# A change to a kernel

A Trainium2 kernel in Tile. Each change is traced through the code before it is run; then its result is given, and at the end why.

## The inputs

From the reference program:

~~~python
D_MODEL = 2048
BATCH = 1
SEQ = 256
DEPTH = 1
DEC_BATCH = 8
DEC_SEQ = 1
PAST_LEN = 2048
PAGE_SIZE = 128
N_META = 16
D_SSM = D_MODEL // 2
SSM_GROUP = 16
N_SSM_GROUPS = D_SSM // SSM_GROUP
SSM_STATE = 64
HEAD_DIM = 64
N_HEADS = (D_MODEL - D_SSM) // HEAD_DIM
N_KV_HEADS = 4
Q_PER_KV = N_HEADS // N_KV_HEADS
D_ATTN = N_HEADS * HEAD_DIM
D_KV = N_KV_HEADS * HEAD_DIM
D_IN = D_SSM + D_ATTN + 2 * D_KV
WINDOW = 128
BLOCK = 128
ROPE_THETA = 10000.0
D_FF = 5632
CONV_W = 3
EPS = 1e-6
NEG = -1e30
kernel_name = "hymba_s5_swa_convffn_step"
_first_inputs = setup_inputs
_narrow_inputs = setup_inputs
~~~

The reference program's inputs, by name, type and shape:

~~~text
x_prompt: float32 [1, 256, 2048]
x_sample: float32 [8, 1, 2048]
cache_k: float32 [1, 8, 128, 4, 64]
cache_v: float32 [1, 8, 128, 4, 64]
state_ssm_re: float32 [1, 8, 64, 64]
state_ssm_im: float32 [1, 8, 64, 64]
state_conv: float32 [1, 8, 2, 11264]
meta_tokens: float32 [16, 2048]
norm_mix_g: float32 [1, 2048]
w_in: float32 [1, 2048, 2560]
q_norm_g: float32 [1, 64]
k_norm_g: float32 [1, 64]
attn_sinks: float32 [1, 16]
lam_re: float32 [1, 64, 64]
lam_im: float32 [1, 64, 64]
log_dt: float32 [1, 64]
ssm_b_re: float32 [1, 64, 64, 16]
ssm_b_im: float32 [1, 64, 64, 16]
ssm_c_re: float32 [1, 64, 16, 64]
ssm_c_im: float32 [1, 64, 16, 64]
ssm_d: float32 [1, 64, 16]
w_glu: float32 [1, 1024, 1024]
b_glu: float32 [1, 1024]
ssm_out_g: float32 [1, 1024]
attn_out_g: float32 [1, 1024]
w_out: float32 [1, 2048, 2048]
norm_ffn_g: float32 [1, 2048]
w_up: float32 [1, 2048, 11264]
conv_w: float32 [1, 3, 11264]
conv_b: float32 [1, 11264]
w_down: float32 [1, 5632, 2048]
~~~

## The kernel

This version passes the check below. Parts that the changes do not touch are left out, as marked.

~~~python
import math
from contextlib import ExitStack, nullcontext
import numpy as np
import concourse.bass as bass
import concourse.tile as tile
from concourse import mybir
from concourse.masks import make_identity
F32 = mybir.dt.float32
FR = mybir.dt.float32r
BF = mybir.dt.bfloat16
I32 = mybir.dt.int32
AF = mybir.ActivationFunctionType
OP = mybir.AluOpType
AX = mybir.AxisListType
PSUM = bass.MemoryType.PSUM
# ... lines 16 to 18 left out
NS = 8
T = NPT + NS
# ... lines 21 to 23 left out
CH = 4
NCH = NPT // CH
UC = NS + NCH + NS
SC_ = NCH + NS
PAST = 2048
EPS = 1e-6
NEG = -1e30
MAGIC = 12582912.0
TWO_PI = 6.283185
C1 = 6.28125
C2 = 0.0019350051879882812
C3 = 2 * math.pi - 6.28125 - 0.0019350051879882812
def rope_tables():
    half = 32
    inv = (10000.0 ** (-np.arange(half) * 2.0 / 64)).astype(np.float32)
    pos = np.concatenate([np.arange(NPT), np.full(NS, PAST)]).astype(np.float32)
    ang = (pos[:, None] * inv[None, :]).astype(np.float32).astype(np.float64)
    c = np.cos(ang).T.astype(np.float32)
    s = np.sin(ang).T.astype(np.float32)
# ... lines 43 to 49 stand in the diff
for _a, _d in VLEN.items():
    _o = 0
    for _n, _l in _d.items():
        VOFF[_n] = (_a, _o, _l)
        _o += _l
def body(ctx, tc, I, O, dbg=None):
    nc = tc.nc
    dbg = dbg or {}
    V, A, G, PE = nc.vector, nc.scalar, nc.gpsimd, nc.tensor
    def tt(o, a, b, op, eng=V):
        return eng.tensor_tensor(o, a, b, op=op)
    def add(o, a, b, eng=V):
        return tt(o, a, b, OP.add, eng)
    def sub(o, a, b, eng=V):
        return tt(o, a, b, OP.subtract, eng)
    def mul(o, a, b, eng=V):
        return tt(o, a, b, OP.mult, eng)
    const = ctx.enter_context(tc.tile_pool(name="const", bufs=1))
    keep = ctx.enter_context(tc.tile_pool(name="keep", bufs=1))
    wpool = ctx.enter_context(tc.tile_pool(name="wpool", bufs=3))
    small = ctx.enter_context(tc.tile_pool(name="small", bufs=2))
    dram = ctx.enter_context(tc.tile_pool(name="dram", bufs=1, space=bass.MemoryType.DRAM))
    order = ctx.enter_context(ExitStack())
    order.enter_context(tc.manual_schedule(engines={PE.engine}))
    def pool(st, name, side="left", bufs=1, **kw):
        if "space" not in kw:
            kw["side"] = side
        return st.enter_context(tc.tile_pool(name=name, bufs=bufs, reuse_waits="tile", **kw))
    vt = {}
    def vload(p, a, eng, tag=None):
        vt[a] = p.tile([128, sum(VLEN[a].values())], F32, name=a, tag=tag or a)
        eng.dma_start(vt[a], I[a])
# ... lines 82 to 98 left out
    ident = const.tile([128, 128], F32)
    make_identity(nc, ident)
# ... lines 101 to 104 left out
    A.copy(cvec[:, 0:1], cvec[:, 0:1])
    V.memset(cvec[:, 1:2], math.pi / 2)
    identb = ap.tile([128, 128], BF, name="identb")
    G.tensor_copy(identb, ident)
    mf = stp.tile([128, 256], F32, name="mf")
    maskb = {}
    for nm in ("A", "B"):
        G.memset(mf, 0.0)
        lo, hi = (0, 16) if nm == "A" else (0, 128)
        keys2 = slice(hi, hi + 128)
        lag = 16 if nm == "A" else 128
        G.affine_select(out=mf[:, lo:hi], in_=mf[:, lo:hi], pattern=[[1, hi]], compare_op=OP.is_ge, fill=NEG,
                        base=127 - lag, channel_multiplier=-1)
        G.affine_select(out=mf[:, keys2], in_=mf[:, keys2], pattern=[[-1, 128]], compare_op=OP.is_ge, fill=NEG,
                        base=0, channel_multiplier=1)
        mb = ap.tile([128, 256], BF, name=f"mask{nm}")
        G.tensor_copy(mb, mf)
        maskb[nm] = mb
    maskM = ap.tile([2, 16, 16], F32, name="maskM")
    G.memset(maskM, 0.0)
    G.affine_select(out=maskM, in_=maskM, pattern=[[0, 16], [-1, 16]], compare_op=OP.is_ge, fill=NEG,
# ... lines 126 to 130 left out
    acc = pool(ps_ctx, "acc", bufs=2, space=PSUM)
    big = pool(ps_ctx, "big", bufs=2, space=PSUM)
    one = pool(ps_ctx, "one", space=PSUM)
    msc = pool(ps_ctx, "msc", space=PSUM)
    def rsqrt(dst, v, n, w):
        t = small.tile([128, 64], F32, name="rq_t")[:n, :w]
# ... lines 137 to 145 left out
    def row_rstd(sqs, n, width, dst, ps):
        ch = (0, 128, n - 128)
        vs = small.tile([128, 3], F32, name="rs_v")
        for i, c in enumerate(ch):
            for k, sq in enumerate(sqs):
                PE.matmul(ps[:, 500 + i:501 + i], sq[:, c:c + 128], ones[:, 0:1], start=k == 0, stop=k == len(sqs) - 1)
        rs = small.tile([128, 3], F32, name="rs_r")
        dg = small.tile([128, 3, 128], F32, name="dg", bufs=1)
        with tc.high_priority():
            V.tensor_scalar(vs, ps[:, 500:503], 1.0 / width, EPS, op0=OP.mult, op1=OP.add)
            rsqrt(rs, vs, 128, 3)
            gate[0] = mul(dg, ident[:, None, :].to_broadcast([128, 3, 128]), rs[:, :, None].to_broadcast([128, 3, 128])).ins
        yield
        PE.matmul(ps[:, 0:384], ones, dg.rearrange("p a b -> p (a b)"), start=True, stop=True)
        A.copy(dst[:, :256], ps[:, :256])
        A.copy(dst[:, 256:], ps[:, 640 - n:384])
# ... lines 162 to 165 left out
    def wload(wv, k0, nk, c0, width):
        w = wpool.tile([128, 1024 // width, width], F32, name="w", tag="w", bufs=3)
        nc.sync.dma_start(w[:, :nk, :], wv[:, k0:k0 + nk, c0:c0 + width])
        return w
    def wsplit(w, nk, width):
        wh = wpool.tile([128, 1024 // width, width], FR, name="wh", tag="wh", bufs=2)
        wl = wpool.tile([128, 1024 // width, width], FR, name="wl", tag="wl", bufs=2)
        with tc.high_priority():
            A.copy(wh[:, :nk, :], w[:, :nk, :])
            sub(wl[:, :nk, :], w[:, :nk, :], wh[:, :nk, :].bitcast(F32))
# ... lines 176 to 185 left out
    def mm3(ps, wh, wl, xh, xl, st, sp):
        PE.matmul(ps, wh, xh, start=st, stop=False)
        PE.matmul(ps, wh, xl, start=False, stop=False)
        PE.matmul(ps, wl, xh, start=False, stop=sp)
    def project(wv, kts, c0, xh, xl, cols, evac, pool=None, width=128, tag="acc", step=8, hold=False):
# ... lines 191 to 198 left out
        def steps():
            ps = [(pool or acc).tile([128, 512], F32, name=f"acc{m}", tag=tag) for m in range(nm)]
            for b, (b0, b1) in enumerate(zip(b0s, ends)):
                ks = kts[b0:b1]
                wh, wl = wget(base + b)
                for m in range(nm):
                    for j, (_, xk) in enumerate(ks):
                        c = slice(m * 128, (m + 1) * 128)
# ... lines 207 to 264 left out
    def prm_small():
        lr, li, ld = vsl("lam_re"), vsl("lam_im"), vsl("log_dt")
# ... lines 267 to 299 left out
        rnd(kk, th, 1.0 / (2 * math.pi))
        for c in (C1, C2, C3):
            V.scalar_tensor_tensor(th, kk, -c, th, op0=OP.mult, op1=OP.add)
        V.tensor_scalar(f, th, 1.0 / (2 * math.pi), 0.5, op0=OP.mult, op1=OP.min)
        V.tensor_scalar(f, f, -0.5, None, op0=OP.max)
        fa, sn, cs = new(), new(), new()
        A.activation(sn, f, AF.Sin, scale=TWO_PI)
        A.activation(fa, f, AF.Abs)
        A.activation(cs, fa, AF.Sin, scale=-TWO_PI, bias=cvec[:, 1:2])
        yield
        pv.update(mag=mag, f=f, cs=cs, sn=sn, new=new, rnd=rnd, lr=lr, li=li)
        yield
    def prm_tables():
# ... lines 313 to 316 left out
        V.tensor_scalar(f2, f, float(CH), None, op0=OP.mult)
        rnd(u1, f2)
        sub(f2, f2, u1)
        V.tensor_scalar(fx, f2, 16.0, None, op0=OP.mult)
        rnd(u1, fx)
        sub(fx, fx, u1)
        io = pp.tile([128, 16], F32, name="io")
        G.iota(io, pattern=[[1, 16]], base=0, channel_multiplier=0, allow_small_or_imprecise_dtypes=True)
        tmp = pp.tile([128, 32, 16], F32, name="tmp")
        yield
        for (src, n, dst) in ((f2, 16, t0), (fx, 5, t1)):
            V.tensor_scalar(u1, src, 3072.0, 3072.0, op0=OP.add, op1=OP.subtract)
            sub(u2, src, u1)
            iob = io[:, None, :n].to_broadcast([128, 32, n])
            mul(dst, u1[:, :, None].to_broadcast([128, 32, n]), iob)
            rnd(tmp[:, :, :n], dst)
            yield
            sub(dst, dst, tmp[:, :, :n])
            mul(tmp[:, :, :n], u2[:, :, None].to_broadcast([128, 32, n]), iob)
            add(dst, dst, tmp[:, :, :n])
            yield
        for h in range(0, 32, 8):
            r8 = slice(h, h + 8)
            sn8, cs8 = snT[:, r8], csT[:, r8]
            add(sn8.rearrange("p r (a b) -> p r a b", b=16), t1[:, r8, :, None].to_broadcast([128, 8, 5, 16]),
                t0[:, r8, None, :].to_broadcast([128, 8, 5, 16]))
            rnd(cs8, sn8)
            sub(sn8, sn8, cs8)
            G.memset(sn8[:, :, NCH:SC_], 0.0)
            yield
        ar, ai = PW[:, 0, :, 0], PW[:, 1, :, 0]
        mag, cs, sn, lr, li = (pv[k] for k in ("mag", "cs", "sn", "lr", "li"))
# ... lines 349 to 352 left out
        mul(ar, mag, cs)
        mul(ai, mag, sn)
        for k, (a, b) in enumerate(((0, 0), (0, 1), (1, 1))):
            mul(u1, PW[:, 0, :, a], PW[:, 0, :, b])
            mul(u2, PW[:, 1, :, a], PW[:, 1, :, b])
            sub(PW[:, 0, :, k + 1], u1, u2)
            mul(u1, PW[:, 0, :, a], PW[:, 1, :, b])
            mul(u2, PW[:, 1, :, a], PW[:, 0, :, b])
            add(PW[:, 1, :, k + 1], u1, u2)
            yield
        V.tensor_scalar(am1, ar, 1.0, None, op0=OP.subtract)
# ... lines 364 to 373 left out
        sub(u1, u1, u2)
        mul(ci, u1, den)
        yield
    def prm_trig():
        for h in range(0, 32, 8):
            r8 = slice(h, h + 8)
# ... lines 380 to 384 left out
    def prm_maps():
        w1 = pq.tile([128, 8, 4, 16], F32, name="w1")
        w2 = pq.tile([128, 8, 4, 16], F32, name="w2")
        ar, ai = PW[:, 0, :, 0], PW[:, 1, :, 0]
        w18, w28 = (w.rearrange("p a b c -> p (a b c)")[:, :256].rearrange("p (r b) -> p r b", b=8) for w in (w1, w2))
        for o, (x, y), f in ((0, (0, 1), sub), (1, (1, 0), add)):
# ... lines 391 to 395 left out
        for h in range(0, 32, 8):
            r_ = slice(h, h + 8)
            Br, Bi = BB[:, r_, 0, 3, :], BB[:, r_, 1, 3, :]
            c, d = (crci[:, k, r_, None].to_broadcast([128, 8, 16]) for k in range(2))
            x, y = w1[:, :, 0], w2[:, :, 0]
            mul(x, br[:, r_], c)
            mul(y, bi[:, r_], d)
            sub(Br, x, y)
            yield
            mul(x, bi[:, r_], c)
            mul(y, br[:, r_], d)
            add(Bi, x, y)
            yield
            pr, pi = (PW[:, k, r_, 2::-1][:, :, :, None].to_broadcast([128, 8, 3, 16]) for k in range(2))
            Rb, Ib = (z[:, :, None, :].to_broadcast([128, 8, 3, 16]) for z in (Br, Bi))
            x, y = w1[:, :, 0:3], w2[:, :, 0:3]
            mul(x, Rb, pr)
            mul(y, Ib, pi)
            yield
            sub(BB[:, r_, 0, 0:3, :], x, y)
            mul(x, Ib, pr)
            yield
            mul(y, Rb, pi)
# ... lines 419 to 443 stand in the diff
    sq = stp.tile([128, 4, T], F32, name="sq")
    sq2 = pp.tile([128, 2, T], F32, name="sq2")
    w_in = I["w_in"].rearrange("(k p) n -> p k n", p=128)
    kts16 = [(k, k) for k in range(16)]
    kvb = [big.tile([128, 2, 512], F32, name=f"kvb{m}", tag="big") for m in range(2)]
    kv_ps = [kvb[m // 2][:, m % 2, :T] for m in range(4)]
    NF = 6
    chunks = ((0, 2), (2, 2), (4, 4), (8, 4), (12, 4))
    kw = {}
    def kv_loads(to):
        for b in range(2 * len(kw), min(to, 16), 2):
            for k, m in chunks:
                if k == b:
                    nc.sync.dma_start(xT[:, k:k + m, :], I["x_t"][:, k:k + m, :])
            kw[b] = wload(w_in, b, 2, 2048, 512)
            if b == 0:
                vload(pp, "vec1", nc.scalar)
# ... lines 461 to 468 left out
    def x_parts(k, m):
        ch = slice(k, k + m)
        A.copy(xh[:, ch, :], xs[:, ch, :])
        sub(xl[:, ch, :], xs[:, ch, :], xh[:, ch, :].bitcast(F32))
    for k, m in chunks:
        kv_loads(k + 2)
        for j in range(k, k + m):
            g = vcol("norm_mix_g", j)
# ... lines 477 to 482 left out
        for b in range(k, k + m, 2):
            kv_loads(b + 6)
            wp = wsplit(kw[b], 2, 512) if k >= NF else None
            for j in range(2):
                for f in range(4):
                    cc = slice(f * 128, (f + 1) * 128)
                    if k < NF:
                        PE.matmul(kv_ps[f], kw[b][:, j, cc], xs[:, b + j, :], start=b + j == 0, stop=False)
# ... lines 491 to 496 left out
        if k < NF:
            x_parts(k, m)
        x_sums(k, m)
    rs1 = row_rstd([sq2[:, 0], sq2[:, 1]], T, D, rsb, one.tile([128, 512], F32, name="rps", tag="one"))
    qg = pool(qg_ctx, "qg")
    vload(qg, "vec3", nc.sync)
    vload(const, "vec2", nc.sync)
    nc.sync.dma_start(Vc0, I["cache_v"][0:4].rearrange("b k d -> k b d"))
    st_ctx.close()
    ssm_ctx = ExitStack()
    sp = pool(ssm_ctx, "ssm", "right")
    SO = sp.tile([128, 2, 9, 32], F32, name="SO")
    csT = sp.tile([128, 32, 80], F32, name="csT")
    snT = sp.tile([128, 32, 80], F32, name="snT")
    PW = sp.tile([128, 2, 32, 4], F32, name="PW")
    crci = sp.tile([128, 2, 32], F32, name="crci")
# ... lines 513 to 519 stand in the diff
    G.tensor_copy(sdp, vsl("ssm_d"))
    h0T = vsl("h0").rearrange("p (i r b) -> p i r b", i=2, b=8)
    run(prm)
    prm = prm_tables()
    kvr = qg.tile([128, 4, T], F32, name="kvr")
    uus = [xgp.tile([128, CH, UC], F32, name=f"uu{i}", bufs=1) for i in range(1)]
# ... lines 526 to 533 stand in the diff
            mul(uu[:, :, NS:NS + NCH].rearrange("p j c -> p c j"), ps[:, :NPT].rearrange("p (c j) -> p c j", j=CH),
# ... lines 535 to 541 stand in the diff
        s = small.tile([128, T], F32, name="rope_s", tag="ta")[:, :n]
        for q in range(4):
            gate_a[0] = A.copy(s[32 * q:32 * q + 32, :], ps[32 * (q ^ 1):32 * (q ^ 1) + 32, :]).ins
        return s
    def squares(ps):
        n = ps.shape[1]
        s = small.tile([128, T], F32, name="sqr_s", tag="tb")[:, :n]
        A.activation(s, ps, AF.Square)
        return s
    def new_values(t, c, n=4):
        for b in range(n):
            nc.gpsimd.dma_start(t[0:1, b, :], vS[c + b:c + b + 1, :])
    def kv_chain():
        for i, (tab, g) in enumerate((("cos", 0), ("sin", 1), ("cos", 2), ("sin", 3))):
            V.scalar_tensor_tensor(qk[:, i, :], vsl(tab), vcol("qk", g), rsb, op0=OP.mult, op1=OP.mult)
        kss = one.tile([128, 512], F32, name="kss", tag="one")
        vts = []
        for m in range(2):
# ... lines 560 to 565 left out
            PE.matmul(kss[:4, :T], sel[:, 15 - 2 * m:19 - 2 * m], s, start=m == 0, stop=m == 1)
# ... lines 567 to 574 left out
        ktp = one.tile([128, 512], F32, name="ktp", tag="one")
        kv_ = small.tile([128, 3, 4], F32, name="kv_")
        kch = ((0, 128), (128, 128), (T - 128, 128))
        for i, (c, n) in enumerate(kch):
            PE.transpose(ktp[:n, 4 * i:4 * i + 4], ks4[:, c:c + n], ident[:4, :4])
        yield
        V.tensor_scalar(kv_.rearrange("p a b -> p (a b)"), ktp[:, 0:12], 1.0 / 64, EPS, op0=OP.mult, op1=OP.add)
        kr = small.tile([128, 3, 4], F32, name="kr")
# ... lines 583 to 585 left out
        for m in range(2):
            for i, (c, n) in enumerate(kch):
                kb = kbs[m, i] = qg.tile([128, 2, 64], F32, name=f"kb{m}{i}")
                G.tensor_copy(kb[:n], kr[:n, i, 2 * m:2 * m + 2, None].to_broadcast([n, 2, 64]))
        for m in range(2):
            vp = one.tile([128, 4, 128], F32, name="vp", tag="one")
            for i, (dst, c, n) in enumerate(((vM, 0, 16), (vA, 16, 128), (vB, 144, 128), (vS, 272, 8))):
                PE.transpose(vp[:n, i, :], vts[m][:, c:c + n], ident)
            for i, (dst, c, n) in enumerate(((vM, 0, 16), (vA, 16, 128), (vB, 144, 128), (vS, 272, 8))):
                A.copy(dst[:, m * 128:(m + 1) * 128], vp[:n, i, :])
# ... lines 596 to 599 left out
        for m in range(2):
            kbp = one.tile([128, 512], F32, name="kbp", tag="one")
            for i, (c, n) in enumerate(kch):
                PE.matmul(kbp[:, c:c + n], kbs[m, i][:n].rearrange("p a b -> p (a b)"), ident[:n, :n], start=True, stop=True)
# ... lines 604 to 606 left out
            for h in range(2):
                for d in range(2):
                    A.copy(kd[64 * d:64 * d + 64, 2 * m + h, :], kT[64 * h:64 * h + 64, m, :])
        nc.sync.dma_start(O["kp"], kT[:, :, 144:272])
        ksp = one.tile([128, 512], F32, name="ksp", tag="one")
        for m in range(2):
            PE.transpose(ksp[:8, m * 128:(m + 1) * 128], kT[:, m, NPT:T], ident)
        yield
        A.copy(kS, ksp[:8, :256])
        nc.sync.dma_start(O["ks"][:, 127, :], kS)
        yield
    qss = msc.tile([128, 512], F32, name="qss", tag="msc")
    qsq, qro = {}, {}
    def q_evac(f):
        def ev(_, ps):
# ... lines 622 to 627 left out
            PE.matmul(qss[:16, :NR], sel[:, 15 - 2 * f:31 - 2 * f], s, start=f == 0, stop=f == 7)
        return ev
    w_out = I["w_out"].rearrange("(k p) n -> p k n", p=128)
    w_glu = I["w_glu"].rearrange("(k p) n -> p k n", p=128)
# ... lines 632 to 635 left out
    def oa_evac(f):
        def ev(_, ps):
            s = small.tile([128, T], F32, name="oas", tag="ta")[:, :NR]
# ... lines 639 to 641 left out
    qs_ = stream([project(w_in, kts16, 1024 + f * 128, xh, xl, slice(C0, T), q_evac(f), hold=True) for f in range(8)])
    us = stream([project(w_in, kts16, i * 128, xh, xl, slice(0, T), u_evac(i), hold=True) for i in range(8)])
    oa = stream([project(w_out, [(8 + k, k) for k in range(8)], f * 128, ah, al, slice(0, NR), oa_evac(f),
                         step=4, hold=True) for f in range(16)])
    wget(-1)
    for f in range(4):
        A.copy(kvr[:, f, :], kv_ps[f])
# ... lines 649 to 662 left out
    def q_norm():
# ... lines 664 to 667 left out
        mul(qd, q16[:, NR - 8:NR, None].to_broadcast([16, 8, 16]), ident[:16, None, :16].to_broadcast([16, 8, 16]))
        yield
        qtp = msc.tile([128, 512], F32, name="qtp", tag="msc")
        qv = small.tile([128, 49], F32, name="qv")
        for i, (_, c, n) in enumerate(QC):
            PE.transpose(qtp[:, 16 * i:16 * i + 16], q16[:, c:c + 128], ident[:16, :16])
        PE.matmul(qtp[:, 48:49], qd.rearrange("p a b -> p (a b)"), ones[:16, 0:1], start=True, stop=True)
        with tc.high_priority():
            V.tensor_scalar(qv, qtp[:, 0:49], 1.0 / 64, EPS, op0=OP.mult, op1=OP.add)
            rsqrt(rq, qv, 128, 49)
            V.tensor_scalar(rq, rq, 0.125, None, op0=OP.mult)
            gate[0] = V.tensor_scalar(nrq, rq, -1.0, None, op0=OP.mult).ins
        yield
    qn = q_norm()
    next(qn)
    next(us)
    run(qn)
    qg_ctx.close()
# ... lines 686 to 692 stand in the diff
    aw_ctx = ExitStack()
    aw = pool(aw_ctx, "attw", bufs=2)
    sm = pool(aw_ctx, "smp")
    Qb = sm.tile([128, 8, 2, 2, 4], F32, name="Qb")
    G.memset(Qb, 0.0)
    qs = qT[:, :, NR - 8:NR].rearrange("p (t k a) b -> p b t k a", t=2, k=2)
    for par in range(2):
        for h in range(2):
            G.tensor_copy(Qb[64 * par:64 * par + 64, :, :, par, h::2], qs[64 * h:64 * h + 64, :, :, par, :])
    sinks = vsl("sinks")
    def att_out(f, src, c, n):
        m = src.shape[1]
        for a in range(m):
            g = vcol("attn_out_g", f + a)
            A.activation(ah[:, f + a, c:c + n], src[:, a], AF.Copy, scale=g)
            V.scalar_tensor_tensor(al[:, f + a, c:c + n], src[:, a], g, ah[:, f + a, c:c + n].bitcast(F32),
                                   op0=OP.mult, op1=OP.subtract)
        z = small.tile([128, T], F32, name="osqt", tag="tb")[:, :m * n].rearrange("p (a b) -> p a b", a=m)
        A.activation(z, src, AF.Square)
        o = osq[:, c:c + n]
        if f == 0:
            add(o, z[:, 0], z[:, 1], eng=G)
        for a in range(2 if f == 0 else 0, m):
            add(o, o, z[:, a], eng=G)
    def att_out_all(o, c, n):
        g = sm.tile([128, 8, n], F32, name=f"gs{n}")
        mul(g, o, vsl("attn_out_g")[:, :, None].to_broadcast([128, 8, n]))
        A.copy(ah[:, :, c:c + n], g)
        sub(al[:, :, c:c + n], g, ah[:, :, c:c + n].bitcast(F32))
        q = sm.tile([128, 8, n], F32, name=f"gq{n}")
        mul(q, o, o)
        V.tensor_reduce(osq[:, c:c + n], q.rearrange("p f b -> p b f"), axis=AX.X, op=OP.add)
    def att_group(nm, kv):
# ... lines 726 to 729 left out
        sps = big.tile([128, 2, 2, 256], F32, name="sps", tag="big")
        for b in range(2):
            PE.matmul(sps[:, b, :, :nk], identb, maskb[nm][:, None, :nk].to_broadcast([128, 2, nk]), start=True, stop=False)
        for r in range(4):
            h = 4 * kv + r
            p = slice(64 * (h % 2), 64 * (h % 2) + 64)
            PE.matmul(sps[:, r % 2, r // 2, :nk], qT[p, h // 2, q0:q0 + 128], kd[p, kv, k0:k0 + nk], start=False, stop=r >= 2)
# ... lines 737 to 743 left out
        V.tensor_reduce(mx.rearrange("p (a b) -> p a b", b=2), sps[:, :, :, :nk].rearrange("p b a k -> p a b k"),
                        axis=AX.X, op=OP.max)
# ... lines 746 to 748 left out
        P = aw.tile([128, 4, 256], F32, name="P", bufs=1)
# ... lines 750 to 761 left out
        ppt = big.tile([128, 2, 4, 128], F32, name="ppt", tag="big")
        for bi, (c, n, vv) in enumerate(blocks):
            for r in range(4):
                PE.transpose(ppt[:n, bi, r, :], P[:, r, c:c + n], ident)
        for bi, (c, n, vv) in enumerate(blocks):
            pt = aw.tile([128, 4, 128], F32, name="pt")
            A.copy(pt[:n], ppt[:n, bi])
            pts.append(pt)
        yield
        ops = msc.tile([128, 2, 128], F32, name="ops", tag="msc")
        for bi, (c, n, vv) in enumerate(blocks):
            for par in range(2):
                PE.matmul(ops[64 * par:64 * par + 64], vv[:n, 64 * kv:64 * kv + 64], pts[bi][:n, par::2, :],
# ... lines 775 to 777 left out
    def att_sample():
        ssp = one.tile([128, 8, 2, 8], F32, name="ssp", tag="one")
        def pair(name):
            return sm.tile([128, 512], F32, name=name, tag="kv", bufs=3)
        Vc1 = []
        for c in (0, 4):
            KTs = []
            for b in (c, c + 2):
                KT = pair("KT").rearrange("p (t b k) -> p t b k", t=2, b=2)
                nc.sync.dma_start(KT, I["ck_t"][:, :, b:b + 2])
                G.tensor_copy(KT[:, :, :, 0], kT[:, :, NPT + b:NPT + b + 2])
                KTs.append(KT)
            yield
            for b in range(4):
                for t in range(2):
                    PE.matmul(ssp[:, c + b, t, :], KTs[b // 2][:, t, b % 2, :], Qb[:, c + b, t].rearrange("p a b -> p (a b)"),
                              start=True, stop=True)
        for b in (4, 6):
            Vc1.append(pair("Vc1").rearrange("p (b d) -> p b d", b=2))
            nc.gpsimd.dma_start(Vc1[-1], I["cache_v"][b:b + 2].rearrange("b k d -> k b d"))
        sT = sm.tile([128, 128], F32, name="sT")
        A.copy(sT, ssp.rearrange("p a b c -> p (a b c)"))
# ... lines 800 to 802 left out
        s2 = one.tile([128, 128], F32, name="s2", tag="one")
        PE.transpose(s2, sT, ident)
# ... lines 805 to 807 left out
        V.tensor_reduce(mx, s2, axis=AX.X, op=OP.max)
# ... lines 809 to 812 left out
        A.activation(Ps, s2, AF.Exp, scale=sc, bias=ng, accum_out=den)
        A.activation(se, sk, AF.Exp, bias=ng)
# ... lines 815 to 817 left out
        V.tensor_scalar(Ps, Ps, rec, None, op0=OP.mult)
        yield
        p2 = one.tile([128, 128], F32, name="p2", tag="one")
        PE.transpose(p2, Ps, ident)
        PTs = sm.tile([128, 8, 2, 8], F32, name="PTs")
        A.copy(PTs.rearrange("p a t b -> p (a t b)"), p2)
        yield
        osp = one.tile([128, 2, 8, 8], F32, name="osp", tag="one")
        for c in (0, 4):
            if c:
                yield
            for b in range(4):
                for t in range(2):
                    PE.matmul(osp[:, t, c + b, :], (Vc1[b // 2][:, b % 2] if c else Vc0[:, b])[:, 128 * t:128 * t + 128], PTs[:, c + b, t], start=True, stop=True)
        oS = sm.tile([128, 8, 8], F32, name="oS")
        for s_ in range(2):
            for par in range(2):
                A.copy(oS[64 * par:64 * par + 64].rearrange("p (t s a) b -> p t s a b", t=2, s=2)[:, :, s_],
# ... lines 836 to 839 left out
    def att_meta():
        mps = [p.tile([2, 8, 16], F32, name="mps", tag=n) for p, n in ((one, "one"), (msc, "msc"))]
        for h in range(16):
            p = slice(64 * (h % 2), 64 * (h % 2) + 64)
            PE.matmul(mps[h % 2][:, h // 2, :], qT[p, h // 2, 0:2], kd[p, h // 4, 0:16], start=True, stop=True)
        mS = small.tile([128, T], F32, name="mS", tag="ta")[:2, :256].rearrange("p (h k) -> p h k", k=16)
        mst = aw.tile([2, 4, 16], F32, name="mst", bufs=1)
        def b16(x):
            return x[:, :, None].to_broadcast([2, 16, 16])
        rm = rq[:2, 32:48].rearrange("p (a b) -> p a b", b=2)
        for b in range(2):
            mul(mS.rearrange("p (a b) k -> p a b k", b=2)[:, :, b], mps[b], rm[:, :, b, None].to_broadcast([2, 8, 16]))
        add(mS, mS, maskM)
        mm, ms, md, mr = (mst[:, i, :] for i in range(4))
        V.tensor_reduce(mm, mS, axis=AX.X, op=OP.max)
        tt(mm, mm, sinks[:2, :], OP.max)
        sub(mS, mS, b16(mm))
        A.activation(mS, mS, AF.Exp)
        sub(ms, sinks[:2, :], mm)
        A.activation(ms, ms, AF.Exp)
        yield
        V.tensor_reduce(md, mS, axis=AX.X, op=OP.add)
# ... lines 862 to 865 left out
        mtp = one.tile([16, 16, 2], F32, name="mtp", tag="one")
        for h in range(16):
            PE.transpose(mtp[:, h, :], mS[:, h, :], ident[:2, :2])
        mT = aw.tile([16, 16, 2], F32, name="mT", bufs=1)
        A.copy(mT, mtp)
        yield
        mop = one.tile([128, 8, 2], F32, name="mop", tag="one")
        for kv in range(4):
            for par in range(2):
                PE.matmul(mop[64 * par:64 * par + 64, 2 * kv:2 * kv + 2, :], vM[:, 64 * kv:64 * kv + 64],
                          mT[:, 4 * kv + par:4 * kv + 4:2, :], start=True, stop=True)
        oM = sm.tile([128, 8, 2], F32, name="oM")
        A.copy(oM, mop)
# ... lines 879 to 899 left out
            next(gs_[i])
        slices(prm, 1)
        for _ in range(UD[i - 1][1]):
            next(us)
        next(gs_[i - 1])
        slices(prm, 3)
        for _ in range(UD[i - 1][2]):
            next(us)
        side(SD[i - 1][1])
    run(us)
    for g in (mg, sg, prm, trig):
        run(g)
    tc.keep_in_program_order(nc.gpsimd.dma_start(O["ks"][:, 0:127, :], I["cache_k"][:, 1:, :]))
    tc.keep_in_program_order(nc.gpsimd.dma_start(O["vs"][:, 0:127, :], I["cache_v"][:, 1:, :]))
    aw_ctx.close()
# ... lines 915 to 983 stand in the diff
        for c in range(2):
            zz = z[:, c].rearrange("p a b -> p (a b)")
            V.tensor_tensor_scan(zz, d0[i].rearrange("p a b -> p (a b)"), zz, 0.0, op0=OP.mult, op1=OP.add)
        yield
        sr, si = s[:, 0, :, NS + 1:], s[:, 1, :, NS + 1:]
        mul(s[:, :, :, NS + 1:], z, cs[:, None].to_broadcast([128, 2, 4, SC_]))
        mul(q, z[:, ::-1], sn[:, None].to_broadcast([128, 2, 4, SC_]))
        yield
        sub(sr, sr, q[:, 0])
        add(si, si, q[:, 1])
# ... lines 994 to 1016 stand in the diff
    yT = gy.tile([128, 8, NR], F32, name="yT")
    ors = gy.tile([128, NR], F32, name="ors")
# ... lines 1019 to 1026 stand in the diff
        A.activation(yT[:, i, 2:NR - 8].rearrange("p (c j) -> p c j", j=CH),
                     yr[:, :, NS + 4:].rearrange("p j c -> p c j"), AF.Gelu_apprx_tanh)
        yield
    gels = [gelu(i) for i in range(8)]
    ssm_load(0)
    next(oa)
    next(ors_)
    ssm_in(0)
    ssm_load(1)
    for h in range(4):
        nc.sync.dma_start(x2[:, 4 * h:4 * h + 4], I["x_t"][:, 4 * h:4 * h + 4, C0:T])
    next(oa)
    next(ors_)
    ssm_fir(0)
    st_ = ssm_state(0)
    next(st_)
    ssm_in(1)
    next(oa)
    run(st_)
    ssm_fir(1)
# ... lines 1047 to 1053 stand in the diff
        ssm_out(i)
        if i < 6:
            ssm_load(i + 2)
        next(st_, None)
        for _ in range(OA[i][1]):
            next(oa)
        if i < 6:
            ssm_in(i + 2)
        run(st_)
        for _ in range(OA[i][2]):
            next(oa)
        if i >= 1:
            next(gels[i - 1])
            next(gels[i - 1])
        if i < 6:
            ssm_fir(i + 2)
# ... lines 1070 to 1087 left out
    V.tensor_scalar(half[:, 0:8], vsl("b_glu"), 0.5, None, op0=OP.mult)
    V.tensor_scalar(half[:, 8:16], vsl("ssm_out_g"), 0.5, None, op0=OP.mult)
    def g_evac(f):
        def ev(_, ps):
            s = small.tile([128, T], F32, name="sg", tag="ta")[:, :NR]
# ... lines 1093 to 1097 left out
            z = zq if f == 0 else z7 if f == 7 else small.tile([128, T], F32, name="zz", tag="tb")[:, :NR]
            A.activation(z, s, AF.Square)
            V.scalar_tensor_tensor(zl[:, f, :], s, g, zh[:, f, :].bitcast(F32), op0=OP.mult, op1=OP.subtract)
            if 0 < f < 7:
                add(zq, zq, z, eng=G)
        return ev
    def o_evac(f):
        def ev(_, ps):
            s = small.tile([128, T], F32, name="os", tag="ta")[:, :NR]
# ... lines 1107 to 1110 left out
            g = vcol("norm_ffn_g", f)
            A.activation(x2h[:, f, :], x, AF.Copy, scale=g)
            z = small.tile([128, T], F32, name="xz", tag="tb")[:, :NR]
            A.activation(xq if f == 0 else z, x, AF.Square)
            V.scalar_tensor_tensor(x2l[:, f, :], x, g, x2h[:, f, :].bitcast(F32), op0=OP.mult, op1=OP.subtract)
            if f:
                add(xq, xq, z, eng=G)
        return ev
    gs_ = stream([project(w_glu, k8, f * 128, yh, yl, slice(0, NR), g_evac(f), step=4, hold=True) for f in range(8)])
    os_ = [project(w_out, k8, f * 128, zh, zl, slice(0, NR), o_evac(f), step=4, hold=True,
                   **(dict(pool=big, tag="big") if f == 2 else {})) for f in range(16)]
    def parts_y(i):
        A.copy(yh[:, i], yT[:, i])
        sub(yl[:, i], yT[:, i], yh[:, i].bitcast(F32))
# ... lines 1125 to 1133 left out
    zr_ = row_rstd([zq, z7], NR, 4096, zr, msc.tile([128, 512], F32, name="zps", tag="msc"))
# ... lines 1135 to 1149 left out
    facc = pool(ffn_ctx, "facc", bufs=8, space=PSUM)
    fq = pool(ffn_ctx, "ffn2")
    fw = pool(ffn_ctx, "ffnw", bufs=2)
    xT = x2
    cin = fq.tile([128, 88, 20], F32, name="cin")
    nc.scalar.dma_start(cin, I["conv_in"])
    tc.keep_in_program_order(nc.gpsimd.dma_start(O["sc"], I["state_conv"][:, 1, :]))
    spre = fq.tile([128, 88, 8], F32, name="spre")
    stmp = fw.tile([128, 88, 8], F32, name="stmp", bufs=1)
    old = cin[:, :, 4:20].rearrange("p n (b j) -> p n b j", j=2)
    bc8 = [cin[:, :, j:j + 1].to_broadcast([128, 88, 8]) for j in range(4)]
    mul(spre, old[:, :, :, 0], bc8[0], eng=G)
    add(spre, spre, bc8[3], eng=G)
    mul(stmp, old[:, :, :, 1], bc8[1], eng=G)
    add(spre, spre, stmp, eng=G)
    coll = fq.tile([128, 88, 10], F32, name="coll")
    w_up = I["w_up"].rearrange("(k p) n -> p k n", p=128)
    w_down = I["w_down"].rearrange("(k p) n -> p k n", p=128)
# ... lines 1168 to 1170 left out
    def conv(n, ps, name):
        up = fw.tile([128, NR], F32, name="up")
        mul(up, ps, xr)
        G.tensor_copy(coll[:, n, :], up[:, NR - 10:NR])
        c = fw.tile([128, NY], F32, name=name, bufs=4)
# ... lines 1176 to 1181 left out
    for half in range(2):
        for mp in range(NH // 2):
# ... lines 1184 to 1186 left out
            def gate_evac(m, ps):
# ... lines 1188 to 1191 left out
                A.copy(hh[:, i, :], c)
                sub(hl[:, i, :], c, hh[:, i, :].bitcast(F32))
            base = (half * NH + 2 * mp) * 128
            g = project(w_up, kts16, base, x2h, x2l, slice(0, NR), val_evac, pool=facc, width=256, step=4)
# ... lines 1196 to 1204 left out
            run(project(w_up, kts16, DFF + base, x2h, x2l, slice(0, NR), gate_evac, pool=facc, width=256))
        for mp in range(8):
            def d_evac(m, ps):
                f = 2 * mp + m
                x2 = xT[:, f, 2:]
                add(x2, x2, ps)
                if half == 1 and m == 1:
                    nc.scalar.dma_start(O["y"][:, f - 1:f + 1, :], xT[:, f - 1:f + 1, 2:])
            run(project(w_down, [(half * NH + i, i) for i in range(NH)], mp * 256, hh, hl, slice(0, NY), d_evac, pool=facc, width=256))
    nc.scalar.dma_start(O["conv"], coll)
    ffn_ctx.close()
_OUTS = {"y": (128, 16, NY), "kp": (128, 2, 128), "vp": (128, 256), "ks": (8, 128, 256), "vs": (8, 128, 256),
         "states": (128, 2, 9, 32), "conv": (128, 88, 10), "sc": (8, 11264)}
def prepare(I):
    I = {k: np.asarray(v) for k, v in I.items()}
    x = np.concatenate([I["meta_tokens"], I["x_prompt"][0], I["x_sample"][:, 0]])
    a = {}
    a["x_t"] = np.ascontiguousarray(x.T.reshape(16, 128, T).transpose(1, 0, 2))
    def col(v):
        return v.reshape(-1, 128).T
# ... lines 1225 to 1242 stand in the diff
        a[n] = np.ascontiguousarray(np.concatenate([v[k] for k in d], 1))
    cw = np.concatenate([I["conv_w"][0], I["conv_b"], I["state_conv"][0].reshape(16, -1)])
    a["conv_in"] = np.ascontiguousarray(cw.reshape(20, 88, 128).transpose(2, 1, 0))
    ck = I["cache_k"][0].reshape(8, 128, 2, 128)
    a["ck_t"] = np.ascontiguousarray(ck.transpose(3, 2, 0, 1))
# ... lines 1248 to 1255 stand in the diff
    st = r["states"].transpose(1, 2, 3, 0).reshape(2, 9, 64, 64)
    cv = r["conv"].transpose(2, 1, 0).reshape(10, 11264)
    kp = r["kp"].transpose(2, 1, 0).reshape(1, 1, 128, 4, 64)
    sc = np.stack([r["sc"], cv[2:]], 1)[None]
    out = (y[None, :256], y[256:, None], kp, r["vp"].reshape(1, 1, 128, 4, 64), st[0][None, :1], st[1][None, :1],
           cv[None, None, :2], r["ks"].reshape(1, 8, 128, 4, 64), r["vs"].reshape(1, 8, 128, 4, 64),
           st[0][None, 1:], st[1][None, 1:], sc)
    return tuple(np.ascontiguousarray(o) for o in out)
def kernel(**inputs):
    import concourse.bacc as bacc
    from concourse.bass_utils import run_bass_kernel_spmd
    arrays = prepare(inputs)
    nc = bacc.Bacc("TRN2", target_bir_lowering=False, num_devices=1)
    I = {n: nc.dram_tensor(n, a.shape, F32, kind="ExternalInput").ap() for n, a in arrays.items()}
    O = {n: nc.dram_tensor("out_" + n, s, F32, kind="ExternalOutput").ap() for n, s in _OUTS.items()}
    with tile.TileContext(nc, schedule_with_timeline_sim=True) as tc, ExitStack() as ctx:
        body(ctx, tc, I, O)
    r = run_bass_kernel_spmd(nc, [arrays], core_ids=[0])
    return finish({n: r.results[0]["out_" + n] for n in _OUTS})
~~~

## The check

Each version is built for the chip and then run in the instruction-level simulator with its race detector on. The run must end, and the outputs must be finite and agree with the reference within bounds. A version can fail by a data race, a semaphore race, a deadlock, NaN or inf, wrong values, a read of memory that it has not written, or a refusal by the build. The simulator fills memory that was never written with NaN and refuses most reads of bytes that still belong to an earlier tile. Tile gives a tile its slot at its first write; tiles of one tag take their slots in the order in which the code first writes them, while other ready work may be reordered; a deadlock over slots is found when the kernel is built.

## Change 1, to the kernel above

~~~diff
--- before.py
+++ after.py
@@ -43,7 +43,7 @@
     return (np.ascontiguousarray(np.concatenate([c, c, c, c], 0)),
             np.ascontiguousarray(np.concatenate([-s, s, -s, s], 0)))
 VLEN = {"vec0": dict(norm_mix_g=16, norm_ffn_g=16, ssm_out_g=8, attn_out_g=8, b_glu=8, qk=4, sinks=16, sinkcol=1),
-        "vec1": dict(lam_re=32, lam_im=32, log_dt=32, ssm_d=32),
+        "vec1": dict(lam_re=32, lam_im=32, log_dt=32, ssm_d=8),
         "vec4": dict(b_re=512, b_im=512), "vec5": dict(c_re=512, c_im=512),
         "vec2": dict(h0=512), "vec3": dict(cos=T, sin=T)}
 VOFF = {}
@@ -419,25 +419,26 @@
             add(BB[:, r_, 1, 0:3, :], x, y)
             yield
         vload(pq, "vec5", nc.sync, "vb")
-        R0, N0 = CC[:, :, 0, 0, :], CC[:, :, 1, 0, :]
+        R0, N0 = CZ[:, :, 0, :], CZ[:, :, 1, :]
         A.copy(R0, vsl("c_re").rearrange("p (r h) -> p r h", h=16))
         A.activation(N0, vsl("c_im").rearrange("p (r h) -> p r h", h=16), AF.Copy, scale=-1.0)
         yield
+        c1, c2 = (w.rearrange("p a b c -> p (a b c)").rearrange("p (a b c) -> p a b c", b=16, c=4) for w in (w1, w2))
         for h in range(0, 32, 8):
             r_ = slice(h, h + 8)
-            pr, pi = (PW[:, k, r_, :, None].to_broadcast([128, 8, 4, 16]) for k in range(2))
-            Rb, Nb = (z[:, r_, None, :].to_broadcast([128, 8, 4, 16]) for z in (R0, N0))
-            mul(w1, Rb, pr)
-            yield
-            mul(w2, Nb, pi)
-            yield
-            add(CC[:, r_, 0, 1:, :], w1, w2)
-            yield
-            mul(w1, Nb, pr)
-            yield
-            mul(w2, Rb, pi)
-            yield
-            sub(CC[:, r_, 1, 1:, :], w1, w2)
+            pr, pi = (PW[:, k, r_, None, :].to_broadcast([128, 8, 16, 4]) for k in range(2))
+            Rb, Nb = (z[:, r_, :, None].to_broadcast([128, 8, 16, 4]) for z in (R0, N0))
+            mul(c1, Rb, pr)
+            yield
+            mul(c2, Nb, pi)
+            yield
+            add(CC[:, r_, 0], c1, c2)
+            yield
+            mul(c1, Nb, pr)
+            yield
+            mul(c2, Rb, pi)
+            yield
+            sub(CC[:, r_, 1], c1, c2)
             yield
     def b8(x):
         return x[:, :, None].to_broadcast([128, 32, 8])
@@ -513,7 +514,7 @@
     mg4 = sp.tile([128, 32], F32, name="mg4")
     ah0 = sp.tile([128, 2, 32, 8], F32, name="ah0")
     mask = sp.tile([128, SC_], F32, name="mask")
-    sdp = sp.tile([128, 32], F32, name="sdp")
+    sdp = sp.tile([128, 8], F32, name="sdp")
     V.memset(mask, 1.0)
     V.memset(mask[:, 0:1], 0.0)
     V.memset(mask[:, NCH:SC_], 0.0)
@@ -526,8 +527,8 @@
     for t in uus:
         G.memset(t[:, 1:CH, 0:NS], 0.0)
         G.memset(t[:, 0:CH - 1, NS + NCH:UC], 0.0)
-    ud = dram.tile([8, 128, CH, UC], F32, name="ud")
-    yd = dram.tile([8, 128, 4, SC_], F32, name="yd")
+    ud = dram.tile([8, CH, 16, 8, UC], F32, name="ud")
+    yd = dram.tile([8, 128, 2, 2, SC_], F32, name="yd")
     def u_evac(i):
         def ev(_, ps):
             uu = uus[0]
@@ -535,7 +536,8 @@
                 rsb[:, :NPT].rearrange("p (c j) -> p c j", j=CH))
             mul(uu[:, 0, 0:NS], ps[:, NPT:T], rsb[:, NPT:T])
             G.tensor_copy(uu[:, CH - 1, NS + NCH:UC], uu[:, 0, 0:NS])
-            nc.sync.dma_start(ud[i], uu)
+            for j in range(CH):
+                nc.sync.dma_start(ud[i, j].rearrange("h r c -> r h c"), uu[:, j, :])
         return ev
     qk = qg.tile([128, 4, T], F32, name="qk")
     def rot(ps, n):
@@ -686,7 +688,8 @@
     pp_ctx.close()
     sp2 = pool(ssm_ctx, "ssm2", "right")
     BB = sp2.tile([128, 32, 2, CH, 16], F32, name="BB")
-    CC = sp2.tile([128, 32, 2, CH + 1, 16], F32, name="CC")
+    CZ = sp2.tile([128, 32, 2, 16], F32, name="CZ")
+    CC = sp2.tile([128, 32, 2, 16, CH], F32, name="CC")
     pq = pool(pq_ctx, "prm2", "right")
     vload(pq, "vec4", nc.sync, "vb")
     prm = prm_maps()
@@ -915,69 +918,69 @@
     pq_ctx.close()
     xg_pool.close()
     sw = pool(ssm_ctx, "ssmw", "right", bufs=2)
-    Bbs = [sw.tile([128, 4, 2 * CH, 2, 16], F32, name=f"Bb{i}", bufs=1) for i in range(2)]
     C0s = [sw.tile([128, 4, 2, 2, 16], F32, name=f"C0b{i}", bufs=1) for i in range(2)]
-    Cb = sw.tile([128, 4, 2 * CH, 2, 16], F32, name="Cb", bufs=1)
-    FIRs = [sw.tile([128, 4, CH, 32], F32, name=f"FIR{i}", bufs=1) for i in range(2)]
-    DIs = [sw.tile([128, 4, 32], F32, name=f"DI{i}", bufs=1) for i in range(2)]
-    for t in (Bbs[0], C0s[0]):
-        V.memset(t, 0.0)
-    for t in (DIs[0], FIRs[0], Bbs[1], C0s[1], Cb, DIs[1], FIRs[1]):
+    kzs = [sw.tile([128, 2 * CH - 1, 16], F32, name=f"kz{i}", bufs=1) for i in range(2)]
+    eye = small.tile([128, 16], F32, name="eye", tag="rq_t")
+    eyed = sw.tile([128, 8, 16], F32, name="eyed", bufs=1)
+    V.tensor_reduce(eye, ident.rearrange("p (b h) -> p h b", h=16), axis=AX.X, op=OP.add)
+    mul(eyed, eye[:, None, :].to_broadcast([128, 8, 16]), sdp[:, :, None].to_broadcast([128, 8, 16]))
+    for t in (*C0s, *kzs):
         G.memset(t, 0.0)
     SO4 = SO.rearrange("p c b r -> p c r b")
-    Li, U2, S, d0 = {}, {}, {}, {}
+    Li, U2, S, d0, FIR = {}, {}, {}, {}, {}
     def ssm_load(i):
         r4 = slice(4 * i, 4 * i + 4)
-        U2[i] = sw.tile([128, 4, UC], F32, name="U2", bufs=3)
-        for j in range(CH):
-            nc.sync.dma_start(U2[i][32 * j:32 * j + 32], ud[i, :, j, :].rearrange("(r q) c -> q r c", r=4))
+        U2[i] = sw.tile([128, 8, UC], F32, name="U2", bufs=3)
+        for x in range(2):
+            nc.sync.dma_start(U2[i][64 * x:64 * x + 64], ud[i].rearrange("j h r c -> (j h) r c"))
         for g in range(2):
             q = slice(64 * g, 64 * g + 64)
-            A.copy(Bbs[i % 2][q, :, :, g, :], BB[q, r4].rearrange("p r c j h -> p r (c j) h"))
-            A.copy(C0s[i % 2][q, :, :, g, :], CC[q, r4, :, 0, :])
-        mul(DIs[i % 2][96:128], sdp[96:128, r4, None].to_broadcast([32, 4, 32]),
-            ident[96:128, None, 96:128].to_broadcast([32, 4, 32]), eng=G)
+            G.tensor_copy(C0s[i % 2][q, :, :, g, :], CZ[q, r4])
         d0[i] = sw.tile([128, 4, SC_], F32, name="d0")
         mul(d0[i], mg4[:, r4, None].to_broadcast([128, 4, SC_]), mask[:, None, :].to_broadcast([128, 4, SC_]), eng=G)
-    def bv(i):
-        return Bbs[i % 2].rearrange("p r (c j) g h -> p r c (j g h)", c=2)
+    def bmap(i, r):
+        return BB[:, 4 * i + r].rearrange("p c j h -> p (c j h)")
     def ssm_in(i):
-        Li[i] = sw.tile([128, 4, 2, 128], F32, name="Li")
-        lps = big.tile([128, 4, 2, 128], F32, name="lps", tag="big")
+        Li[i] = sw.tile([128, 4, 128], F32, name="Li")
+        lps = one.tile([128, 4, 128], F32, name="lps", tag="one")
         for r in range(4):
-            for c in range(2):
-                PE.transpose(lps[:, r, c, :], bv(i)[:, r, c], ident)
-        for h in range(2):
-            A.copy(Li[i][:, 2 * h:2 * h + 2], lps[:, 2 * h:2 * h + 2])
+            PE.transpose(lps[:, r, :], bmap(i, r), ident)
+        A.copy(Li[i], lps)
+        ktp = msc.tile([128, CH, 16], F32, name="ktp", tag="msc")
+        for c in range(2):
+            for r in range(4):
+                PE.matmul(ktp[32 * r:32 * r + 32].rearrange("p j h -> p (j h)"), C0s[i % 2][:, r, c].rearrange("p g h -> p (g h)"),
+                          bmap(i, r)[:, 64 * c:64 * c + 64], start=c == 0, stop=c == 1)
+        kz = kzs[i % 2]
+        A.copy(kz[:, 0:CH - 1], ktp[:, 0:CH - 1])
+        add(kz[:, CH - 1], ktp[:, CH - 1], eyed[:, i])
     def ssm_fir(i):
-        FIR = FIRs[i % 2]
-        C0v = C0s[i % 2].rearrange("p r c g h -> p r c (g h)")
-        kps = one.tile([128, 4, 32], F32, name="kps", tag="one")
-        for r in range(4):
-            for c in range(2):
-                PE.matmul(kps[:, r, :], bv(i)[:, r, c], C0v[:, r, c], start=c == 0, stop=c == 1)
-        add(kps[96:128], kps[96:128], DIs[i % 2][96:128])
-        A.copy(FIR[:, :, 3], kps)
-        for j in range(3):
-            A.copy(FIR[32 * j:32 * j + 32, :, 2], kps[32 * j + 32:32 * j + 64])
-        A.copy(FIR[0:64, :, 1], kps[64:128])
-        A.copy(FIR[0:32, :, 0], kps[96:128])
+        kz = kzs[i % 2]
+        fps = msc.tile([128, CH, 128], F32, name="fps", tag="msc")
+        for j in range(CH):
+            k = sw.tile([128, 2, 64], F32, name="kz2", bufs=2)
+            G.tensor_copy(k, kz[:, None, CH - 1 - j:2 * CH - 1 - j, :].rearrange("p o j h -> p o (j h)").to_broadcast([128, 2, 64]))
+            PE.transpose(fps[:, j, :], k.rearrange("p o a -> p (o a)"), ident)
+        FIR[i] = sw.tile([128, 8, 16, CH], F32, name="FIR")
+        A.copy(FIR[i].rearrange("p r h j -> p j r h"), fps.rearrange("p j (r h) -> p j r h", h=16))
     def ssm_state(i):
         r4 = slice(4 * i, 4 * i + 4)
         cs, sn = csT[:, r4, :SC_], snT[:, r4, :SC_]
         S[i] = s = sw.tile([128, 2, 4, SC_ + NS + 1], F32, name="S")
         G.memset(s[:, :, :, NS:NS + 1], 0.0)
         G.tensor_copy(s[:, :, :, 0:NS], h0T[:, :, r4, :])
-        vps = big.tile([128, 4, 2, 128], F32, name="vps", tag="big")
+        vps = big.tile([128, 2, 4, 128], F32, name="vps", tag="big")
         for r in range(4):
-            for c in range(2):
-                PE.matmul(vps[:, r, c, :SC_], Li[i][:, r, c, :], U2[i][:, r, NS:UC], start=True, stop=True)
+            for g in range(2):
+                for c in range(2):
+                    x, y = slice(64 * c, 64 * c + 64), slice(64 * g, 64 * g + 64)
+                    PE.matmul(vps[y, c, r, :SC_], Li[i][x, r, y], U2[i][x, 2 * r + g, NS:UC], start=True, stop=True)
         z = sw.tile([128, 2, 4, SC_], F32, name="z", bufs=1)
         q = sw.tile([128, 2, 4, SC_], F32, name="q", bufs=1)
         def both(x):
-            return x[:, :, None].to_broadcast([128, 4, 2, SC_])
-        mul(z.rearrange("p c r n -> p r c n"), vps[:, :, :, :SC_], both(cs))
-        mul(q.rearrange("p c r n -> p r c n"), vps[:, :, ::-1, :SC_], both(sn))
+            return x[:, None].to_broadcast([128, 2, 4, SC_])
+        mul(z, vps[:, :, :, :SC_], both(cs))
+        mul(q, vps[:, ::-1, :, :SC_], both(sn))
         yield
         add(z[:, 0], z[:, 0], q[:, 0])
         sub(z[:, 1], z[:, 1], q[:, 1])
@@ -994,23 +997,20 @@
         G.tensor_copy(SO[:, :, 0, r4], s[:, :, :, NS + NCH])
         add(SO4[:, :, r4, 1:9], s[:, :, :, NS + NCH + 1:], ah0[:, :, r4, :], eng=G)
         yield
-    def ssm_maps(i):
-        r4 = slice(4 * i, 4 * i + 4)
-        for g in range(2):
-            p = slice(64 * g, 64 * g + 64)
-            A.copy(Cb[p, :, :, g, :].rearrange("p r (c j) h -> p r c j h", c=2), CC[p, r4, :, 1:, :])
     def ssm_out(i):
-        Cv = Cb.rearrange("p r (c j) g h -> p r c (j g h)", c=2)
-        yps = one.tile([128, 4, SC_], F32, name="yps", tag="one")
-        for r in range(4):
+        yps = big.tile([128, 2, 2, 256], F32, name="yps", tag="big")
+        for h in range(2):
             for part in range(3):
-                if part < 2:
-                    lhs, rhs = Cv[:, r, part], S[i][:, part, r, 0:SC_]
-                else:
-                    lhs, rhs = FIRs[i % 2][:, r].rearrange("p j q -> p (j q)"), U2[i][:, r, 0:SC_]
-                PE.matmul(yps[:, r, :], lhs, rhs, start=part == 0, stop=part == 2)
-        ysb = sw.tile([128, 4, SC_], F32, name="ysb")
-        A.copy(ysb, yps)
+                for o in range(2):
+                    for g in range(2):
+                        r, x, y = 2 * h + o, slice(64 * g, 64 * g + 64), slice(64 * o, 64 * o + 64)
+                        if part < 2:
+                            lhs, rhs = CC[x, 4 * i + r, part], S[i][x, part, r, 0:SC_]
+                        else:
+                            lhs, rhs = FIR[i][x, 2 * r + g], U2[i][x, 2 * r + g, 0:SC_]
+                        PE.matmul(yps[y, g, h, :SC_], lhs.rearrange("p h j -> p (h j)"), rhs, start=part == 0, stop=part == 2)
+        ysb = sw.tile([128, 2, 2, SC_], F32, name="ysb")
+        A.copy(ysb, yps[:, :, :, :SC_])
         nc.sync.dma_start(yd[i], ysb)
     gy_ctx = ExitStack()
     gy = pool(gy_ctx, "gy")
@@ -1019,8 +1019,8 @@
     ors_ = row_rstd([osq], NR, 1024, ors, msc.tile([128, 512], F32, name="orps", tag="msc"))
     def gelu(i):
         yr = gy.tile([128, CH, SC_], F32, name="yr", bufs=2)
-        for r in range(4):
-            nc.sync.dma_start(yr[32 * r:32 * r + 32], yd[i, :, r, :].rearrange("(j q) c -> q j c", j=CH))
+        for k in range(4):
+            nc.sync.dma_start(yr[32 * k:32 * k + 32], yd[i, :, k // 2, k % 2, :].rearrange("(q j) c -> q j c", j=CH))
         yield
         A.activation(yT[:, i, 0:2], yr[:, 2:4, NS + 3], AF.Gelu_apprx_tanh)
         A.activation(yT[:, i, NR - 8:NR], yr[:, 0, 0:NS], AF.Gelu_apprx_tanh)
@@ -1047,7 +1047,6 @@
     for i in range(8):
         st_ = ssm_state(i + 1) if i < 7 else iter(())
         next(st_, None)
-        ssm_maps(i)
         for _ in range(OA[i][0]):
             next(oa)
         next(st_, None)
@@ -1225,18 +1224,19 @@
     def gp(v):
         v = v.reshape((32, 128) + v.shape[2:])
         return np.moveaxis(v, 0, 1).reshape(128, -1)
+    cp = np.arange(1024).reshape(8, 2, 2, 2, 16).transpose(0, 3, 1, 2, 4).reshape(-1)
     qg, kg = I["q_norm_g"][0], I["k_norm_g"][0]
     swap = np.concatenate([np.arange(32, 64), np.arange(32)])
     cos, sin = rope_tables()
     h0 = [gp(np.moveaxis(I[n][0], 0, 2)) for n in ("state_ssm_re", "state_ssm_im")]
-    v = dict(norm_mix_g=col(I["norm_mix_g"]), norm_ffn_g=col(I["norm_ffn_g"]), ssm_out_g=col(I["ssm_out_g"]),
-             attn_out_g=col(I["attn_out_g"]), b_glu=col(I["b_glu"]),
+    v = dict(norm_mix_g=col(I["norm_mix_g"]), norm_ffn_g=col(I["norm_ffn_g"]), ssm_out_g=col(I["ssm_out_g"][0][cp]),
+             attn_out_g=col(I["attn_out_g"]), b_glu=col(I["b_glu"][0][cp]),
              qk=np.stack([np.tile(g, 2) for g in (qg, qg[swap], kg, kg[swap])], 1),
              cos=cos, sin=sin, lam_re=gp(I["lam_re"][0]), lam_im=gp(I["lam_im"][0]),
              log_dt=gp(np.repeat(I["log_dt"][0][:, None], 64, 1)),
              b_re=gp(I["ssm_b_re"][0]), b_im=gp(I["ssm_b_im"][0]),
              c_re=gp(I["ssm_c_re"][0].transpose(0, 2, 1)), c_im=gp(I["ssm_c_im"][0].transpose(0, 2, 1)),
-             h0=np.concatenate(h0, 1), ssm_d=np.tile(I["ssm_d"][0].reshape(32, 32).T, (4, 1)),
+             h0=np.concatenate(h0, 1), ssm_d=I["ssm_d"][0].reshape(8, 128).T,
              sinks=np.tile(I["attn_sinks"], (128, 1)), sinkcol=np.tile(I["attn_sinks"][0], 8)[:, None])
     for n, d in VLEN.items():
         assert all(v[k].shape == (128, w) for k, w in d.items())
@@ -1248,8 +1248,10 @@
     a["cache_k"] = I["cache_k"][0].reshape(8, 128, 256)
     a["cache_v"] = I["cache_v"][0].reshape(8, 128, 256)
     a["state_conv"] = I["state_conv"][0]
-    for n in ("w_in", "w_glu", "w_out", "w_up", "w_down"):
+    for n in ("w_in", "w_up", "w_down"):
         a[n] = I[n][0]
+    a["w_glu"] = np.ascontiguousarray(I["w_glu"][0][cp][:, cp])
+    a["w_out"] = np.concatenate([I["w_out"][0][cp], I["w_out"][0][1024:]])
     return a
 def finish(r):
     y = r["y"].transpose(2, 1, 0).reshape(NY, D)
~~~

### Trace

1. Hunks in diff order.
- `VLEN`: `ssm_d` 32 → 8 columns.
- `prm_maps`: `R0`, `N0` move to a new tile `CZ`. `CC` becomes [128,32,2,16,4], with h before j, built through reshaped `w1`, `w2`.
- `sdp`: [128,8].
- `ud`: [8,4,16,8,84]; `yd`: [8,128,2,2,76]. `u_evac` issues four DMAs per tile.
- `sp2`: `CZ` added, `CC` smaller.
- `sw`: `Bbs`, `Cb`, `FIRs`, `DIs` removed; `kzs`, `eyed`, `kz2`, a per-i `FIR` added; `eye` is added in `small` (tag `rq_t`).
- `ssm_load`: `U2` becomes [128,8,84] with two copies.
- `ssm_in`: `lps` moves from `big` to `one`; a new `ktp` uses tag `msc`. `ssm_fir`: `kps` in `one` is replaced by `fps` in `msc`.
- `ssm_state`: `vps` reordered to [c, r]. `ssm_out`: `yps` moves from `one` to `big`. `ssm_maps` removed with its call.
- `gelu`: new `yd` view. `prepare`: channel permutation `cp` on `ssm_out_g`, `b_glu`, `w_glu`, `w_out`; `ssm_d` as [128,8].

2. Constants: NPT = 16+256 = 272, T = 280, NCH = 68, UC = 84, SC_ = 76. The pair index is R = 4i+r, group 8i+2r+g, and the channel inside tile i is p = 16(2r+g)+h.

3. Does `CC` keep its values? `c1` views 8·4·16 = 512 elements as [8,16,4]. `Rb` repeats along j, `pr` along h, so part 0 is R·pr + N·pi and part 1 is N·pr − R·pi, as before, with powers 1 to 4 at j = 0..3. `CZ` is written by the two `A` instructions before the loop reads it. Holds.

4. The DRAM round trip. Source `uu[:, j, :]` is [128,84]; destination `ud[i, j].rearrange("h r c -> r h c")` is [8,16,84]. Row p = 16·r8+h matches in element order. The shapes differ in rank, though the counts agree at 10752; the Trainium skill does not say whether unequal ranks are accepted. The SBUF side steps partitions in dim 0 only, which is legal. The load `"j h r c -> (j h) r c"` merges because j steps 16 rows of h; it yields [64,8,84], matching `U2[i][64*x:64*x+64]`. This leaves a small build risk.

5. FIR values. `BB[..., 3, :]` is B and j = 0..2 carry powers 3,2,1, so `ktp[:, j]` is K at lag 3−j. Lags 3,2,1 go to `kz` slots 0..2, slot 3 takes K0 + D·eye, slots 4..6 stay zero from the memset. `eye[p,h']` is 1 where p%16 = h', and `eyed` scales it by D of channel 128i+p. For output j, `kz[3-j:7-j]` gives K at lag j−jj at input slot jj: j=0 gives K0,0,0,0, and j=3 gives K3..K0. After the transpose, partition 64o+16jj+h' matches `U2`. Correct.

6. PSUM flags and banks. `ktp` runs c outside r, with `start=c == 0`; r selects quadrant 32r, and a first matmul clears its bits only in the quadrants written, per the Trainium skill's PSUM page, so four open groups do not disturb each other. In `vps`, [2,4,128] puts c in its own 2 KiB bank, and c is also the row tile. In `yps`, [2,2,256] puts g, the row tile, in its own bank; h=1 starts after h=0 has stopped. No row tiles share a bank. `add(kz[:, CH - 1], ktp[:, CH - 1], eyed[:, i])` has one PSUM input. The GpSimd copies touch SBUF only.

7. Output order. `yps` partition 64o+4h+j with columns (g, hh), r = 2·hh+o; `gelu` with k = 2g+hh places it at 32k+16o+h, so the channel order is (g, hh, o, h). `cp` reshapes (i, hh, o, g, h) and transposes to (i, g, hh, o, h). It agrees, and rows and columns of `w_glu`, rows of `w_out` and both vectors follow it.

8. Slots. `msc` is `pool(ps_ctx, "msc", space=PSUM)`, so bufs = 1. PSUM adds to acc 2 + big 2·2 + one 1 + msc 1 = 8 banks, with no spare. Who holds `msc` while the SSM prologue runs? The line `ors_ = row_rstd([osq], NR, 1024, ors, msc.tile([128, 512], F32, name="orps", tag="msc"))` names another `msc` tile. Its generator first writes `ps[:, 500 + i:501 + i]`, then reaches `yield`; only afterwards come `PE.matmul(ps[:, 0:384], ones, ...)` and the two `A.copy` reads of `ps`.

9. The prologue by hand, from printed lines:
- `ssm_load(0)`, `next(oa)`.
- `next(ors_)`: `orps` gets its first write and takes the only `msc` slot, then the generator yields.
- `ssm_in(0)`: `lps` in `one`, its copy, then `ktp`, first written by `PE.matmul(ktp[32 * r:...])`, needing the `msc` slot.
- `ssm_load(1)`, the `x2` loads, `next(oa)`.
- `next(ors_)`: the matmul into `ps[:, 0:384]` and the copies that finish `orps`.

10. Can PE issue the second `orps` matmul ahead of `ktp`? `order.enter_context(tc.manual_schedule(engines={PE.engine}))` holds PE to the written order. So `ktp`'s first matmul waits for `orps` to be released; that release waits for the copies, which wait for the PE matmul standing behind `ktp` in the same queue. This closes a cycle. Before the change `ssm_in` wrote `lps` in `big` and nothing in `msc`, and `ssm_fir` used `one`, so the prologue never met this tile.

11. Is there an escape? `orps` and `ktp` share the tag string and pool. The `ps` argument is created early, but the slot is given at first write, which is in the first `next(ors_)`, before `ssm_in(0)`. Could `ktp` come first in the slot order? The code order puts `orps` first, and PE's order agrees. `reuse_waits="tile"` changes the granularity of a wait, not the number of slots. The unseen lines 162 to 165 come after the copies and can only lengthen the hold. No escape is printed.

12. The remaining places: `fps` in `ssm_fir(0)` follows the second `next(ors_)` and would be fine. `kzs` alternate, with `ssm_fir(i)` before `ssm_in(i+2)`. The `eye` tile takes 16 of the 64 columns of `rq_t` and ends at `eyed`. Space in `sw` shrinks.

13. Weighing: the values and PSUM layout hold; the DMA rank mismatch is only a possible refusal. The slot cycle between `orps` and `ktp` on the single `msc` buffer holds on every schedule with PE in written order, and the build should find it. The forecast is a deadlock.

Verdict before the run: it deadlocks (chance of passing: 5 in 100).

### Result

The version deadlocked.

~~~text
DeadlockException: Deadlock detected!
Tile wh_2682 (needed by I-2684, InstTensorCopy from kernel.py::174) is waiting for a slot of tag 'wh' (without tag= or offset=, a tile's tag is its name) of pool 'wpool' (bufs=2); all of that tag's slots are held by wh_2378, wh_2540.
Tile w_2804 (needed by I-2805, InstDMACopy from kernel.py::168) is waiting for a slot of tag 'w' (without tag= or offset=, a tile's tag is its name) of pool 'wpool' (bufs=3); all of that tag's slots are held by w_2376, w_2538, w_2680.
Tile U2_2949 (needed by I-2950, InstDMACopy from kernel.py::935) is waiting for a slot of tag 'U2' (without tag= or offset=, a tile's tag is its name) of pool 'ssmw' (bufs=3); all of that tag's slots are held by U2_2530, U2_2593, U2_2791.
Tile d0_2796 (needed by I-2797, InstTensorTensor from kernel.py::60) is waiting for a slot of tag 'd0' (without tag= or offset=, a tile's tag is its name) of pool 'ssmw' (bufs=2); all of that tag's slots are held by d0_2535, d0_2598.
Tile S_2871 (needed by I-2872, InstMemset from kernel.py::970) is waiting for a slot of tag 'S' (without tag= or offset=, a tile's tag is its name) of pool 'ssmw' (bufs=2); all of that tag's slots are held by S_2634, S_2723.
Tile ktp_2582 (needed by I-2583, InstMatmult from kernel.py::952) is waiting for a slot of tag 'msc' of pool 'msc' (bufs=1); all of that tag's slots are held by orps_2529.
If the tiles on a line above must be live at the same time, raise bufs= for their tag or give some of them another tag.
  line 1273, in kernel: with tile.TileContext(nc, schedule_with_timeline_sim=True) as tc, ExitStack() as ctx:
~~~

## Trying a fix

Steps 9 to 11 found this fault. The message's last wait is their cycle: `ktp_2582` wants the one slot of tag `msc` (bufs=1), held by `orps_2529`, whose second matmul stands behind `ktp` on PE. The full `wh`, `w`, `U2`, `d0` and `S` tags are the backlog.

~~~diff
--- before.py
+++ after.py
@@ -947,5 +947,5 @@
             PE.transpose(lps[:, r, :], bmap(i, r), ident)
         A.copy(Li[i], lps)
-        ktp = msc.tile([128, CH, 16], F32, name="ktp", tag="msc")
+        ktp = one.tile([128, CH, 16], F32, name="ktp", tag="one")
         for c in range(2):
             for r in range(4):
~~~

`ktp` now follows `lps` in `one`, and `lps` is released by `A.copy(Li[i], lps)`, which needs no later PE instruction. `fps` stays in `msc`, but its first write follows the second `next(ors_)`. `ktp` takes 64 floats per partition, so the bank count stays 8. The remaining risk is a fault that the deadlock hid, in values or in the new layouts; the trace's checks of values and flags make that the smaller part. Chance of passing: 84 in 100.

The patched version passed the check.

The pass shows that moving `ktp` was enough: no second deadlock, race or wrong value showed, though the patched version was not run on a chip. The patch cures the fault for the check and keeps the whole change. It gives up an overlap: the first `ktp` matmul now waits until `A.copy(Li[i], lps)` frees `one`. `fps` may stay in `msc`, and no other place needs mending.

## Why change 1 failed

The deciding rule is that a tile takes its slot at its first write and keeps it until its last use. That a tile takes its slot at its first write is stated with the check; the single slot and PE's written order come from the code. So every PE instruction that an `msc` tile held across a `yield` still needs must stand before PE's first write of the next one. Before the change, `ssm_in` used `big` and `ssm_fir` used `one`, so nothing asked for `msc` between the two `next(ors_)` calls.

On a chip. The build stops while the instructions are being ordered, so no program exists and nothing reaches a chip.

The trace in hindsight. The forecast was right, and steps 8 to 10 decided it. Step 10 and the text of the fix call the `orps` matmul behind `ktp` the second; it is the fourth, since the loop over `ch` first issues three, into columns 500 to 502. The cycle is the same. The recount agrees: 2 + 4 + 1 + 1 = 8 PSUM banks, and 128·84 = 10752 elements in `u_evac`, 2688 per partition group of 32. Step 4's doubt over DMA ranks did not stop the build, and the patched version passes with those DMAs unchanged, so they are accepted. Step 11 mentions the left-out lines after the copies but does not rest on them. The failing version never reached the values of steps 5 to 7; the patched version keeps that arithmetic, with only `ktp` in another bank, and its outputs agree with the reference. Step 12's reading of `fps` also holds: it stayed in `msc` and the build went through.

To carry over. When a change moves a tile, in PSUM or SBUF, into a tag whose slots can all be held, find every generator that already holds a tile of that tag across a `yield`, and check whether an instruction that the held tile still needs stands behind the new first write on an engine kept in written order.
